# A change to a kernel

A Trainium2 kernel in Tile. Each change is traced through the code before it is run; then its result is given, and at the end why.

## The inputs

From the reference program:

~~~python
D_MODEL = 1024
BATCH = 1
SEQ = 256
DEPTH = 2
GRID_W = 64
CTX_LEN = 256
BLOCK = 128
WINDOW = 128
ROPE_THETA = 10000.0
A_HQ = 8
A_HKV = 2
A_HD = 64
B_H = 4
B_HD = 64
B_VD = 2 * B_HD
C_HQ = 8
C_HKV = 2
C_HD = 128
N_EXPERTS = 16
N_GROUPS = 4
EXPERTS_PER_GROUP = N_EXPERTS // N_GROUPS
TOP_K = 2
D_EXPERT = 512
N_EVEN = (DEPTH + 1) // 2
N_ODD = DEPTH // 2
ALPHA = (2 * DEPTH) ** 0.25
BETA = (8 * DEPTH) ** -0.25
LN_EPS = 1e-5
QK_EPS = 1e-6
SUBLN_EPS = 1e-5
EVEN_SPLITS = (A_HQ * A_HD, A_HKV * A_HD, A_HKV * A_HD, B_H * 2 * B_HD, B_H * 2 * B_HD, B_H * B_VD)
EVEN_IN = sum(EVEN_SPLITS)
EVEN_OUT = A_HQ * A_HD + B_H * B_VD
ODD_SPLITS = (C_HQ * C_HD, C_HKV * C_HD, C_HKV * C_HD)
ODD_IN = sum(ODD_SPLITS)
ODD_OUT = C_HQ * C_HD
kernel_name = 'hybrid_diffusion_window_diff_axial_moe'
_drawn_inputs = setup_inputs
def setup_inputs(seed: int = 0) -> dict:
    key = jax.random.key(seed)
    ks = jax.random.split(key, 25)
    def nrm(k, shape, s):
        return jax.random.normal(k, shape, jnp.float32) * s
    return {
        'x': nrm(ks[0], (BATCH, SEQ, D_MODEL), 1.0),
        'c': nrm(ks[1], (BATCH, D_MODEL), 1.0),
        'ctx': nrm(ks[2], (BATCH, CTX_LEN, D_MODEL), 1.0),
        'c_ctx': nrm(ks[3], (D_MODEL,), 1.0),
        'w_mod': nrm(ks[4], (DEPTH, D_MODEL, 6 * D_MODEL), 0.5 * D_MODEL ** -0.5),
        'b_mod': nrm(ks[5], (DEPTH, 6 * D_MODEL), 0.02),
        'ln_g': 1.0 + nrm(ks[6], (DEPTH, 2, D_MODEL), 0.02),
        'ln_b': nrm(ks[7], (DEPTH, 2, D_MODEL), 0.02),
        'w_in_even': nrm(ks[8], (N_EVEN, D_MODEL, EVEN_IN), D_MODEL ** -0.5),
        'w_out_even': nrm(ks[9], (N_EVEN, EVEN_OUT, D_MODEL), BETA * EVEN_OUT ** -0.5),
        'sink_logits': nrm(ks[10], (N_EVEN, A_HQ), 0.5),
        'lam_q1': nrm(ks[11], (N_EVEN, B_HD), 0.1),
        'lam_k1': nrm(ks[12], (N_EVEN, B_HD), 0.1),
        'lam_q2': nrm(ks[13], (N_EVEN, B_HD), 0.1),
        'lam_k2': nrm(ks[14], (N_EVEN, B_HD), 0.1),
        'subln_g': 1.0 + nrm(ks[15], (N_EVEN, B_VD), 0.02),
        'w_in_odd': nrm(ks[16], (N_ODD, D_MODEL, ODD_IN), D_MODEL ** -0.5),
        'w_out_odd': nrm(ks[17], (N_ODD, ODD_OUT, D_MODEL), BETA * ODD_OUT ** -0.5),
        'q_norm_g': 1.0 + nrm(ks[18], (N_ODD, C_HD), 0.02),
        'k_norm_g': 1.0 + nrm(ks[19], (N_ODD, C_HD), 0.02),
        'w_router': nrm(ks[20], (D_MODEL, N_EXPERTS), D_MODEL ** -0.5),
        'b_router': nrm(ks[21], (N_EXPERTS,), 0.01),
        'w_gate': nrm(ks[22], (DEPTH, N_EXPERTS, D_MODEL, D_EXPERT), D_MODEL ** -0.5),
        'w_up': nrm(ks[23], (DEPTH, N_EXPERTS, D_MODEL, D_EXPERT), D_MODEL ** -0.5),
        'w_down': nrm(ks[24], (DEPTH, N_EXPERTS, D_EXPERT, D_MODEL), BETA * D_EXPERT ** -0.5),
    }
def setup_inputs(seed=0):
    import zlib
    import numpy as np
    out = dict(_drawn_inputs(seed))
    spreads = {}
    factors = {'b_mod': 3.574,
     'sink_logits': 200.0,
     'lam_q1': 5.094,
     'lam_k1': 8.0,
     'lam_q2': 8.0,
     'lam_k2': 8.0,
     'subln_g': 27.693,
     'q_norm_g': 76.123,
     'k_norm_g': 79.739,
     'b_router': 3.593}
    for name, (base, spread) in spreads.items():
        noise = np.random.default_rng([zlib.crc32(name.encode()), seed]).standard_normal(out[name].shape)
        drawn = base * np.exp(spread * noise) if base else spread * noise
        out[name] = jnp.asarray(drawn.astype(out[name].dtype))
    for name, factor in factors.items():
        out[name] = (out[name] * factor).astype(out[name].dtype)
    return out
~~~

## The kernel

This version passes the check below. Parts that the changes do not touch are left out, as marked.

~~~python
import math
import numpy as np
import concourse.bass as bass
import concourse.tile as tile
from concourse import mybir
from concourse.masks import make_identity
F32 = mybir.dt.float32
F32R = mybir.dt.float32r
BF = mybir.dt.bfloat16
I32 = mybir.dt.int32
AF = mybir.ActivationFunctionType
ALU = mybir.AluOpType
AX = mybir.AxisListType
PSUM = bass.MemoryType.PSUM
DRAM = bass.MemoryType.DRAM
IOA = bass.IndirectOffsetOnAxis
NOSYNC = mybir.DependencyInfo(mybir.DependencyClass.NoSync, mybir.DependencyReason.DATA)
P = 128
D = 1024
NE = 16
ALPHA = 4.0 ** 0.25
LAM0 = 0.2
BIG = 1.0e6
NEG = -1.0e30
FAR = 8192.0
RING = 6
RING2 = 6
# ... lines 28 to 34 stand in the diff
    {"first": 13, "static": (128, 32, 64), "sorder": (1, 0, 2),
     "dyn": (256, 160, 160, 128, 96, 64, 64, 32, 32, 32, 32, 32, 32),
     "order": (8, 9, 3, 0, 12, 5, 1, 11, 2, 4, 6, 10, 7)},
    {"first": 11, "static": (32, 32, 32), "sorder": (0, 1, 2),
     "dyn": (192, 128, 96, 64, 64, 64, 32, 32, 32, 32),
     "order": (0, 7, 9, 4, 3, 2, 1, 5, 8, 6)},
)
def ndyn(l):
# ... lines 43 to 52 stand in the diff
    def add(name, a):
        nonlocal off
        a = np.ascontiguousarray(np.asarray(a, np.float32).reshape(P, -1))
        parts[name] = (len(start) - 1, off - start[-1], a)
        off += a.shape[1]
    def rope_tables(nm, hd):
        q = hd // 4
        inv = (np.float32(10000.0) ** (-np.arange(q, dtype=np.float32) / np.float32(q))).astype(np.float32)
        n = np.arange(256)
        ar = ((n // 64).astype(np.float32)[:, None] * inv).astype(np.float32)
        ac = ((n % 64).astype(np.float32)[:, None] * inv).astype(np.float32)
# ... lines 64 to 66 left out
        add(nm + "c", c.reshape(2, P, hd).transpose(1, 0, 2))
        add(nm + "s", s.reshape(2, P, hd).transpose(1, 0, 2))
    i, j = np.arange(P)[:, None], np.arange(P)[None, :]
    start.append(off)
# ... lines 71 to 74 left out
    start.append(off)
    rope_tables("r1", 128)
    start.append(off)
# ... lines 78 to 92 left out
    for R in (128, 64, 32):
        add(f"jm{R}", p[:, None] // R == np.arange(P // R)[None, :])
    for l in range(2):
        c = CAPS[l]
# ... lines 97 to 100 left out
        for r0, R in blocks_of(l):
            nj.append(np.full(P, 128 // R))
            jj.append(p // R)
# ... lines 104 to 106 left out
    start.append(off)
    return {k: (v[0], v[1], v[2].shape[1]) for k, v in parts.items()}, start, np.ascontiguousarray(arr)
def slots_of(l):
    c = CAPS[l]
# ... lines 111 to 113 left out
def blocks_of(l):
    return [b for _, _, cap in slots_of(l) for b in cut(cap)]
CL, CPART, CONST = const_layout()
SYNC = mybir.DependencyInfo(mybir.DependencyClass.Sync, mybir.DependencyReason.DATA)
class K:
    def __init__(self, tc, a):
# ... lines 120 to 124 left out
        self.rot = []
    def wdma(self, *pairs):
        for dst, src in pairs:
            i = self.nc.sync.dma_start(dst, src)
# ... lines 129 to 134 left out
    def ring_add(self, pool, n, pos=0):
        self.rot[pos:pos] = [(pool, n, f"w{pool.name}")] * n
    def ring_drop(self, pool):
        self.rot = [x for x in self.rot if x[0] is not pool]
    def wtile(self, shape):
        x = self.rot.pop(0)
        self.rot.append(x)
        pool, n, tag = x
        return pool.tile(shape, F32, name=tag, tag=tag, bufs=n)
    def wload(self, src, K, n):
        kk = 2048 // n
        ts = []
        for k in range(0, K, kk):
# ... lines 148 to 154 stand in the diff
    def phase(self, kind):
        if self.c_pp:
            self.c_pp()
        g = self.tc.tile_pool(name=f"pp{self.npp}", bufs=1, space=PSUM)
        self.npp += 1
        self.pp = g.__enter__()
        self.c_pp = lambda: g.__exit__(None, None, None)
        if kind == "attn":
            self.pmap = {"s": ("s", 2), "tr": ("tr", 2), "o": ("o", 1), "acc": ("acc", 2), "m": ("m", 1)}
        else:
            self.pmap = {"acc": ("acc", 4), "tr": ("tr", 3), "ix": ("ix", 1)} if kind == "moe0" else \
                {"acc": ("acc", 3), "tr": ("tr", 2), "ix": ("ix", 1), "c": ("c", 2)}
    def warm(self, n, role, after=None):
        nc = self.nc
        ps = self.psum([P, 512], role)
        x = self.onesb[:, None, :].to_broadcast([P, 4, P])
        for _ in range(n):
# ... lines 172 to 188 left out
    def rows(self, dst, col, n):
        nc = self.nc
        ps = self.psum([8 * n, P], "tr")
# ... lines 192 to 195 left out
        d = self.dp.tile([8 * n, P], F32, name=f"rows{self.ndr}")
# ... lines 197 to 201 left out
        ps = self.psum([8, P], "tr")
# ... lines 203 to 207 left out
        for R, v in dst.items():
# ... lines 209 to 211 left out
    def spread(self, cols, n, tag):
        pt = self.psum([8 * n, P], "tr")
        self.tr(pt, cols)
        x = self.ep.tile([8 * n, 8, P], F32, name="spr", tag=tag)
# ... lines 216 to 224 left out
    def ln_rows(self, l, i, pool, nm, tags=None):
        r = [pool.tile([P, D], F32, name=f"{nm}{j}", tag=(tags or (nm + "0", nm + "1"))[j]) for j in range(2)]
        for j, src in enumerate(("ln_g", "ln_b")):
            (self.nc.gpsimd if tags else self.nc.sync).dma_start(r[j], bass.AP(tensor=self.a[src].tensor, offset=(2 * l + i) * D, ap=[[0, P], [1, D]]))
# ... lines 229 to 236 left out
    def load(self, dst, src):
        self.nc.sync.dma_start(dst, src)
    def wload1(self, dst, src):
        self.wdma((dst, src))
# ... lines 241 to 258 left out
        ps = self.psum([P, 16], "tr")
# ... lines 260 to 273 left out
    def setup_rest(self):
# ... lines 275 to 279 left out
        for i, nm in enumerate(("ln_g", "ln_b")):
            self.load(r[32 * i:32 * i + 32], a[nm].rearrange("l i (k p) -> (l i k) p", p=P))
# ... lines 282 to 285 left out
        self.load(self.brow16, bass.AP(tensor=a["b_router"].tensor, offset=0, ap=[[0, P], [1, NE]]))
# ... lines 287 to 291 left out
    def mod_load(self, l, r, n, k0=0):
        src = self.a["w_mod"][l].rearrange("(k p) n -> p k n", p=P)
        w = [self.wload(src[:, k:k + 1, 2048 * r:2048 * r + 2048], 1, 2048) for k in range(k0, n)]
# ... lines 295 to 302 left out
    def mod_sum(self, l, r, w):
        V = self.nc.vector
        for k in range(8):
            c = self.cT[:, k, 0:1]
            for n in range(0, 2048, 1024):
                cs = slice(n, n + 1024)
                if k == 0:
                    V.tensor_scalar(w[0][:, cs], w[0][:, cs], c, None, op0=ALU.mult)
                else:
                    V.scalar_tensor_tensor(w[k][:, cs], w[k][:, cs], c, w[k - 1][:, cs], op0=ALU.mult, op1=ALU.add)
        pt = self.mod_rows(w[7:], lambda k: self.nhalf[:, 0:1].to_broadcast([P, 32]))
# ... lines 314 to 320 left out
        ps = self.psum([P, 512], "m")
# ... lines 322 to 326 left out
        pt = self.psum([P, 4, P], "m")
# ... lines 328 to 332 left out
        pt = self.mod_rows(w, lambda k: self.cT[:, k, :])
# ... lines 334 to 340 left out
    def in_cols(self, l, first):
# ... lines 342 to 344 left out
        for c in range(2):
            if first:
# ... lines 347 to 357 left out
    def split(self, hi, lo, src):
        self.nc.scalar.copy(hi, src)
        self.nc.vector.tensor_sub(lo, src, hi)
    def mm3(self, ps, xh, xl, wh, wl, first, last):
        mm = self.nc.tensor.matmul
        mm(ps, xh, wh, start=first, stop=False)
        mm(ps, xh, wl, start=False, stop=False)
        mm(ps, xl, wh, start=False, stop=last)
    def raw_T(self, dst, src, c):
        for k in range(8):
            ps = self.psum([P, 2, P], "tr")
            for t in range(2):
                self.tr(ps[:, t, :], src[:, 2 * c + t, P * k:P * k + P])
            self.nc.any.tensor_copy(dst[:, k, 256 * c:256 * c + 256], ps.rearrange("p a b -> p (a b)"))
    def affine_split(self, hh, hl, raw, s, b, c):
        nc = self.nc
        for k in range(8):
            cs = slice(256 * c, 256 * c + 256)
            r = raw[:, k, cs]
            nc.scalar.activation(hh[:, k, cs], r, AF.Identity, scale=s[:, c, k:k + 1], bias=b[:, c, k:k + 1])
# ... lines 378 to 382 left out
            nc.vector.tensor_sub(hl[:, k, cs], t, hh[:, k, cs])
    def tile_hT(self, src, t, s, b):
# ... lines 385 to 387 left out
        for g in range(2):
            ps = self.psum([P, 4, P], "tr")
            for i in range(4):
                k = 4 * g + i
                self.tr(ps[:, i, :], src[:, P * k:P * k + P])
# ... lines 393 to 397 left out
    def chunk(self, src, c0, n):
        return self.wload(src.rearrange("(k p) n -> p k n", p=P)[:, :, c0:c0 + n], 8, n)
    def split_w(self, w, n):
        kk = 2
        ts = []
        for k in range(8):
            if k % kk == 0:
                wh = self.sw.tile([P, kk, n], F32R, name="swh", tag="swh", bufs=self.nsw)
                wl = self.sw.tile([P, kk, n], F32R, name="swl", tag="swl", bufs=self.nsw)
                ts.append((wh, wl))
            self.split(wh[:, k % kk, :], wl[:, k % kk, :], w(k))
        return lambda k: [x[:, k % kk, :] for x in ts[k // kk]]
    def proj_t(self, hh, hl, tk, sw, n):
        ps = self.psum([P, n], "acc")
        for k in range(8):
            self.mm3(ps, hh[:, k, tk], hl[:, k, tk], *sw(k), k == 0, k == 7)
        return ps
    def proj_f(self, h, w, n):
        ps = self.psum([P, n], "acc")
# ... lines 417 to 434 left out
    def unit_load(self, u):
        src = self.a["w_in_even"][0].rearrange("(k p) n -> p k n", p=P)
        if u < 2:
            cs = ((256 * u, 256), (512 + 64 * u, 64), (640 + 64 * u, 64))
        else:
            cs = tuple((768 + 512 * i + 128 * (u - 2), 128) for i in range(3))
        ts = []
        for kh in range(2):
            w = self.wtile([P, 4, 384])
            o = 0
            for c, n in cs:
                self.wdma((w[:, :, o:o + n], src[:, 4 * kh:4 * kh + 4, c:c + n]))
                o += n
            ts.append(w)
        return lambda k: ts[k // 4][:, k % 4, :]
    def unit_proj(self, u, h, sw=None):
# ... lines 451 to 459 left out
        for t in range(4):
            ps = self.proj_t(*h, slice(P * t, P * t + P), sw, 384)
# ... lines 462 to 466 left out
            if A:
                nc.any.tensor_copy(z[:, 320:384], z[:, 256:320])
# ... lines 469 to 472 left out
            nc.any.tensor_copy(qk[:, :, P * t:P * t + P], pt)
        return qk, v
    def attn_load(self):
        a, ap = self.a, self.ap
        self.sink = ap.tile([P, 8], F32, name="sink")
        self.load(self.sink, bass.AP(tensor=a["sink_logits"].tensor, offset=0, ap=[[0, P], [1, 8]]))
        self.lq = self.wk.tile([P, 4, 64], F32, name="lq", tag="rp2", bufs=1)
        for i, nm in enumerate(("lam_q1", "lam_k1", "lam_q2", "lam_k2")):
            self.load(self.lq[:, i], bass.AP(tensor=a[nm].tensor, offset=0, ap=[[0, P], [1, 64]]))
# ... lines 482 to 499 left out
    def attn_a(self, part, g, qk, v, oT):
        nc, wk, sm = self.nc, self.wk, self.sm
        mk = self.mk
        k0, nk = (0, 512) if part == 0 else (256, 256)
        nkt = nk // P
        for i in range(2):
            pr = 2 * g + i
            nsk = self.nsk[:, 2 * pr:2 * pr + 2]
            for tt in range(2):
                t = 2 * part + tt
                pss = []
                st = sm.tile([P, 5, 2], F32, name="st", tag="st")
                for sd in range(2):
                    sl = slice(64 * sd, 64 * sd + 64)
                    ps = self.psum([P, nk], "s")
                    nc.tensor.matmul(ps, qk[sl, i, P * t:P * t + P], qk[sl, 2, k0:k0 + nk], start=True, stop=part == 1)
# ... lines 516 to 518 left out
                    pss.append(ps)
# ... lines 520 to 523 left out
                for sd in range(2):
                    p = wk.tile([P, nk], F32, name="pe", tag="pe", bufs=3)
                    nc.scalar.activation(p, pss[sd], AF.Exp, bias=st[:, 1, sd:sd + 1], scale=0.125,
                                         accum_out=st[:, 4, sd:sd + 1])
                    ex.append(p)
# ... lines 529 to 532 left out
                PT = []
                for sd in range(2):
# ... lines 535 to 539 left out
                    nc.any.tensor_copy(x, pt)
                    PT.append(x)
                po = self.psum([P, P], "o")
                for k in range(nkt):
                    for sd in range(2):
                        nc.tensor.matmul(po[64 * sd:64 * sd + 64, :], v[:, k0 // P + k, :], PT[sd][:, k, :],
                                         start=k == 0, stop=k == nkt - 1, tile_position=(0, 64 * sd), skip_group_check=True)
                nc.any.tensor_copy(oT[:, pr, P * t:P * t + P], po)
    def attn_b(self, part, h, qk, v, oT):
        nc, wk, sm = self.nc, self.wk, self.sm
        k0, nk = (0, 512) if part == 0 else (256, 256)
# ... lines 551 to 553 left out
        for tt in range(2):
# ... lines 555 to 557 left out
            for m in range(2):
                sl = slice(64 * m, 64 * m + 64)
                ps = self.psum([P, nk], "s")
                nc.tensor.matmul(ps, qk[sl, 0, P * t:P * t + P], qk[sl, 1, k0:k0 + nk], start=True, stop=True)
# ... lines 562 to 566 left out
                ex.append(p)
# ... lines 568 to 574 left out
            aT = wk.tile([P, nkt, P], F32, name="aT", tag="PT", bufs=4)
            nc.any.tensor_copy(aT, pt)
            po = self.psum([P, P], "o")
            for k in range(nkt):
                nc.tensor.matmul(po, aT[:, k, :], v[:, k0 // P + k, :], start=k == 0, stop=k == nkt - 1)
# ... lines 580 to 583 left out
            os_.append(ob)
        nc.vector.tensor_scalar(st[:, :, 6], st[:, :, 5], 1.0 / 128.0, None, op0=ALU.mult)
        self.rstd(st[:, :, 7], st[:, :, 6], 2, 1e-5)
        pt = self.psum([P, 2, P], "tr")
# ... lines 588 to 592 left out
    def odd_setup(self):
# ... lines 594 to 596 left out
        for i, nm in enumerate(("q_norm_g", "k_norm_g")):
            self.load(gq[:, i], bass.AP(tensor=a[nm].tensor, offset=0, ap=[[0, P], [1, P]]))
# ... lines 599 to 610 left out
    def odd(self, get_h, oT, pre):
# ... lines 612 to 620 left out
        def kv_tile(t):
# ... lines 622 to 642 left out
            nc.any.tensor_copy(kT[:, :, P * t:P * t + P], pt)
        for t in (2, 3, 0, 1):
            kv_tile(t)
        for c in range(2):
            wq = pre[1 + c]
            for t in range(2):
# ... lines 649 to 659 left out
                nc.any.tensor_copy(qT[:, 4 * c:4 * c + 4, P * t:P * t + P], pt)
        for h in range(8):
            kv = h // 4
            PT = wk.tile([P, 4, 256], F32, name="PT", tag="big", bufs=2)
            for t in range(2):
# ... lines 665 to 676 left out
                nc.any.tensor_copy(PT[:, :, P * t:P * t + P], pt)
# ... lines 678 to 680 left out
            nc.any.tensor_copy(oT[:, h, 0:256], po)
    def norm(self, z, act=False):
# ... lines 683 to 686 left out
        mv = sm.tile([P, 4], F32, name="mv", tag="mv")
        nc.vector.bn_aggr(mv[:, 0:2], bs)
        self.rstd(mv[:, 2:3], mv[:, 1:2], 1, 1e-5)
        if act:
            nc.vector.scalar_tensor_tensor(mv[:, 3:4], mv[:, 0:1], -1.0, mv[:, 2:3], op0=ALU.mult, op1=ALU.mult)
            nc.scalar.activation(z, z, AF.Identity, scale=mv[:, 2:3], bias=mv[:, 3:4])
        else:
            nc.vector.tensor_scalar(z, z, mv[:, 0:1], mv[:, 2:3], op0=ALU.subtract, op1=ALU.mult)
    def out_load(self, l):
        src = (self.a["w_out_even"], self.a["w_out_odd"])[l][0]
        src = src.rearrange("(k p) n -> p k n", p=P)
        return [self.wload(src[:, :, 512 * n:512 * n + 512], 8, 512) for n in range(2)]
    def out_proj(self, l, ts, w, oT, rows, h2d, score):
        nc, wk = self.nc, self.wkb
        for n, t in [(n, t) for n in range(2) for t in ts]:
            c = t // 2
            g1, G2, B2 = [rows[:, 3 * c + i] for i in range(3)]
            cs = slice(512 * n, 512 * n + 512)
            zs = []
            if n:
                zs.append(self.half_T(self.xs[:, t, 0:512], 0))
# ... lines 708 to 713 left out
            nc.vector.tensor_mul(y, ps, g1[:, cs])
            nc.vector.scalar_tensor_tensor(self.xs[:, t, cs], self.xs[:, t, cs], ALPHA if l == 0 else 1.0, y,
# ... lines 716 to 718 left out
            last = t == ts[-1]
            if last:
                w0 = self.warm(7, "m", mm.ins.name)
            zs.append(self.half_T(self.xs[:, t, 512:1024], 1))
            nc.vector.bn_stats(bs[:, 1], self.xs[:, t, 512:1024])
            wg, bl = self.router
            pr = self.psum([P, P], "tr")
            for k in range(8):
                j = k % 4
                nc.tensor.matmul(pr[32 * j:32 * j + 32, :], wg[:, c, k, :], zs[k // 4][:, j, :], start=k < 4, stop=k > 3,
                                 tile_position=(0, 32 * j), skip_group_check=True)
            lp = wk.tile([P, P], F32, name="lp", tag="lp", bufs=1)
            nc.scalar.copy(lp, pr)
            ps = self.psum([P, NE], "tr")
            self.routed = nc.tensor.matmul(ps, lp, self.const("sum4"), start=True, stop=True).ins.name
            mv = self.sm.tile([P, 6], F32, name="mv5", tag="mv5")
            nc.vector.bn_aggr(mv[:, 0:2], bs)
            self.rstd(mv[:, 2:3], mv[:, 1:2], 1, 1e-5)
# ... lines 737 to 748 stand in the diff
                nc.scalar.copy(self.h2s[0][:, t], h2)
                nc.vector.tensor_sub(self.h2s[1][:, t], h2, self.h2s[0][:, t])
            nc.vector.tensor_scalar(sc, sc, 1.0, None, op0=ALU.add)
            nc.vector.reciprocal(sc, sc)
            nc.vector.tensor_mul(mv[:, 4:5], mv[:, 3:4], mv[:, 2:3])
            nc.scalar.activation(z, z, AF.Identity, scale=mv[:, 2:3], bias=mv[:, 4:5])
            if last:
                i = nc.scalar.activation(self.junk, self.nhalf[:, 0:1], AF.Sigmoid)
                self.tc.add_manual_dep(i.ins, e.ins.name, NOSYNC, reason="behind the exponentials")
    def half_T(self, x, h):
        zT = self.wkb.tile([P, 4, P], F32, name="zT", tag=f"zT{h}", bufs=1)
        pt = self.psum([P, 4, P], "tr")
# ... lines 761 to 764 left out
    def mid_rows(self, l, n, pool):
# ... lines 766 to 771 left out
        self.rows(r, G, 3 * n)
        wg = pool.tile([P, n, 8, 32], F32, name=f"wg{l}")
# ... lines 774 to 776 left out
        self.nc.gpsimd.memset(wg, 0.0)
        for c in range(n):
            for i in range(2):
                x = wg[:, c, :, 0:NE] if i else self.wk0.tile([P, 8, NE], F32, name="wb", tag="cr", bufs=2)
                V.tensor_tensor(x, self.wr, G[:, 3 * c + 2 - i][:, :, None].to_broadcast([P, 8, NE]), op=ALU.mult)
                V.tensor_reduce(sb[:, c, i], x.rearrange("p k e -> p e k"), axis=AX.X, op=ALU.add)
        ps = self.psum([P, n * 2 * NE], "tr")
        self.nc.tensor.matmul(ps, self.nhalf[:, 0:1].to_broadcast([P, P]), sb.rearrange("p c i e -> p (c i e)"), start=True, stop=True)
        V.tensor_scalar(bl.rearrange("p c i e -> p (c i e)"), ps, -2.0, None, op0=ALU.mult)
        self.router = wg, bl
        return r
    def route_a(self, l, T, s, rp):
# ... lines 789 to 792 left out
        def t_(name, *shape, dt=F32):
            return rp.tile([P] + list(shape), dt, name=name)
# ... lines 795 to 838 left out
        st = CAPS[l]["first"]
# ... lines 840 to 844 left out
    def second(self, dst, o, T):
        hi = self.const("tok0", 4, 4)[:, 0:T, 2:3]
        self.nc.vector.scalar_tensor_tensor(dst, o, float(P * T), hi.to_broadcast(list(o.shape)), op0=ALU.mult, op1=ALU.add)
    def pieces(self, dst, src, tmp):
        V = self.nc.vector
        V.tensor_copy(dst(0), src)
        V.tensor_tensor(tmp, src, dst(0), op=ALU.subtract)
        V.tensor_copy(dst(1), tmp)
        V.tensor_tensor(tmp, tmp, dst(1), op=ALU.subtract)
        V.tensor_copy(dst(2), tmp)
    def gates(self, l, T, rp):
# ... lines 856 to 858 left out
        def t_(name, *shape, dt=F32):
            return rp.tile([P] + list(shape), dt, name=name)
# ... lines 861 to 868 left out
        gate = self.gp.tile([P, T, 2], F32, name=f"gate{l}")
        TT(gate, g, m1.to_broadcast([P, T, 2]), op=ALU.mult)
        if l == 0:
            self.gate = gate
            return
        gE = t_("gE", T, NE)
        TT(gE, o[0], gate[:, :, 0:1].to_broadcast([P, T, NE]), op=ALU.mult)
        TT(tmp, o[1], gate[:, :, 1:2].to_broadcast([P, T, NE]), op=ALU.mult)
# ... lines 877 to 879 left out
        st = CAPS[l]["first"]
        RH = self.rt["RH"]
        self.pieces(lambda i: RH[:, :, 0:NS, 1 + 2 * i], gE[:, :, st:st + NS], tmp[:, :, 0:NS])
    def route_b(self, l, T, rp):
# ... lines 884 to 888 left out
        st = CAPS[l]["first"]
        def t_(name, *shape, dt=F32):
            return rp.tile([P] + list(shape), dt, name=name)
# ... lines 892 to 933 left out
    def route_c(self, l, T, rp):
# ... lines 935 to 937 left out
        st = CAPS[l]["first"]
        PM, cnt, big = [self.rt[k] for k in ("PM", "cnt", "big")]
        def t_(name, *shape, dt=F32):
            return rp.tile([P] + list(shape), dt, name=name)
        cap = t_("cap", NE)
        capD = t_("capD", ND)
        V.tensor_copy(cap[:, st:st + NS], self.const(f"scap{l}"))
        TT(big, PM.rearrange("p s e -> p e s"), self.const(f"dcap{l}")[:, None, :].to_broadcast([P, ND, ND]), op=ALU.mult)
        V.tensor_reduce(capD, big, axis=AX.X, op=ALU.add)
        if st:
            V.tensor_copy(cap[:, 0:st], capD[:, 0:st])
        if st < ND:
            V.tensor_copy(cap[:, st + NS:NE], capD[:, st:ND])
        ov = t_("ov", NE)
        TT(ov, cnt[:, 0], cap, op=ALU.subtract)
# ... lines 953 to 957 left out
        self.rt.update(cap=cap, ov=ov)
    def block_index(self, l, T, slots, b, ixs):
# ... lines 960 to 962 left out
        n = sum(len(cut(cap)) for _, _, cap in slots)
        pi = self.psum([P, n, 2], "ix")
        j = 0
        for kind, i, cap in slots:
            sc = i if kind == "s" else NE - ndyn(l) + i
            for r0, R in cut(cap):
# ... lines 969 to 976 left out
        self.finish_index(l, x, y, pi, *([self.const(f"{nm}{l}")[:, b:b + n] for nm in ("nj", "jj")] if l == 0 else (None, None)))
# ... lines 978 to 990 left out
        if nj is None:
            V.tensor_scalar(y, pi[:, :, 1], FAR, None, op0=ALU.add)
            return
        w = self.sm.tile([P, pi.shape[1]], F32, name="ix", tag="ix", bufs=2)
        V.scalar_tensor_tensor(w, pi[:, :, 1], FAR, nj, op0=ALU.add, op1=ALU.mult)
        self.mark = V.tensor_tensor(y, w, jj, op=ALU.add).ins.name
    def expert_load(self, l, kind, i):
        nc, a = self.nc, self.a
        out = []
        if kind == "d":
# ... lines 1001 to 1012 stand in the diff
    def scatter(self, y, si, R, yd, NT):
# ... lines 1014 to 1038 stand in the diff
            nc.vector.tensor_mul(sg, sg, pu)
# ... lines 1040 to 1046 stand in the diff
        ps = self.psum([P, W])
        for k in range(8):
            for j in range(2 * q):
                src = gate(k) if j < q else up(k)
                jj = j % q
                nc.tensor.matmul(ps[R * j:R * j + R, :], xt[:, k, :], src[:, W * jj:W * jj + W],
                                 start=k == 0, stop=k == 7, tile_position=(0, R * j), skip_group_check=True)
        gu = ep.tile([P, W], F32, name="gu", tag="gu")
        nc.any.tensor_copy(gu, ps)
        n = W // P
        pt = self.psum([P, n, 2, q, R], "tr")
        for i in range(n):
            self.tr(pt[:, i].rearrange("p a b c -> p (a b c)"), gu[:, P * i:P * i + P])
        sg = ep.tile([P, n, q, R], F32, name="sgs", tag="sg")
        nc.scalar.activation(sg, pt[:, :, 0], AF.Sigmoid)
        nc.vector.tensor_mul(sg, sg, pt[:, :, 0])
        nc.vector.tensor_mul(aT.rearrange("p (b i) r -> p i b r", b=q), sg, pt[:, :, 1])
        return aT
    def down(self, aT, R, w, out):
        nc = self.nc
        nj = P // R
        W = D // nj
        if R == 128:
# ... lines 1070 to 1076 stand in the diff
            for k in range(4):
                for j in range(nj):
                    nc.tensor.matmul(ps[R * j:R * j + R, :], aT[:, k, :], w(k)[:, W * j:W * j + W],
                                     start=k == 0, stop=k == 3, tile_position=(0, R * j), skip_group_check=True)
            out(ps, slice(0, W))
    def rows_out(self, R):
        y = self.ep.tile([P, D * R // P], F32, name="y", tag="y")
        return y, lambda ps, cs: self.nc.any.tensor_copy(y[:, cs], ps)
    def pick(self, dd, T):
        nc = self.nc
        R = dd.shape[2]
        xt = self.ep.tile([P, 8, R], F32, name="xt", tag="xt")
        kb = min(8, 512 // R)
        for k0 in range(0, 8, kb):
            n = min(kb, 8 - k0)
            pt = self.psum([P, n, R], "tr")
            for k in range(n):
                ks = slice(P * (k0 + k), P * (k0 + k) + P)
                for t in range(T):
                    for i in range(2):
                        nc.tensor.matmul(pt[:, k, :], self.h2s[i][:, t, ks], dd[:, t, :],
                                         start=t == 0 and i == 0, stop=t == T - 1 and i == 1)
            nc.any.tensor_copy(xt[:, k0:k0 + n, :], pt)
        return xt
    def put_out(self, R, gate):
        nc, ep = self.nc, self.ep
        W = D * R // P
        yh = ep.tile([P, W], F32R, name="yh", tag="yh")
        yl = ep.tile([P, W], F32R, name="yl", tag="yl")
        def out(ps, cs):
            n = cs.stop - cs.start
            t = ep.tile([P, n], F32, name="yt", tag="yt")
            nc.vector.scalar_tensor_tensor(t, ps, gate, self.rg[R][:, cs], op0=ALU.mult, op1=ALU.mult)
            nc.scalar.copy(yh[:, cs], t)
            nc.vector.tensor_sub(yl[:, cs], t, yh[:, cs])
# ... lines 1112 to 1130 left out
    def moe(self, l, T, h2d, yd, rp, prep):
        nc = self.nc
        NT = P * T
        slots = slots_of(l)
        nb = len(blocks_of(l))
        ixs = [self.gp.tile([P, nb], I32 if l == 0 else F32, name=f"ix{i}{l}") for i in range(2)]
        b = [0]
        def onehots(blks):
            n = sum(R for _, _, R in blks)
            dd = self.sp.tile([P, T, n], F32R, name="ddr", tag="ddr", bufs=2)
            o = 0
            for sc, r0, R in blks:
                nc.vector.tensor_tensor(dd[:, :, o:o + R], self.const("iota")[:, r0:r0 + R][:, None, :].to_broadcast([P, T, R]),
                                        self.rt["Rs"][:, :, sc:sc + 1].to_broadcast([P, T, R]), op=ALU.is_equal)
                o += R
# ... lines 1146 to 1159 stand in the diff
                    self.scatter(y, z, R, yd, NT)
                    b[0] += 1
        def groups(part):
            out, n = [], 0
            for kind, i, cap in part:
                sc = i if kind == "s" else NE - ndyn(l) + i
                for j, (r0, R) in enumerate(cut(cap)):
                    if not out or n + R > P:
                        out.append([])
                        n = 0
                    out[-1].append((sc, r0, R, (kind, i) if j == 0 else None))
                    n += R
            return out
        todo, held = [], []
        def run1(grs, xt0=None, last=False):
            for g in grs:
                xt, xt0 = xt0 or self.pick(onehots([x[:3] for x in g]), T), None
                while todo:
                    step()
                o = 0
                for sc, r0, R, load in g:
                    todo.append((xt[:, :, o:o + R], R, load))
                    o += R
            while last and todo:
# ... lines 1184 to 1186 left out
        def step():
            xt, R, load = todo.pop(0)
            if load:
                self.w1 = early.pop(0) if early else self.expert_load(l, *load)
            wg, wu, wd = self.w1
            aT = self.hidden(xt, R, wg, wu)
# ... lines 1193 to 1196 left out
            self.down(aT, R, wd, out)
            held.append((y, R, x))
        def flush():
            while held:
                self.put(*held.pop(0), T)
        NS = NE - ndyn(l)
        early = [self.expert_load(l, *s[:2]) for s in slots[:NS]] if l else []
# ... lines 1204 to 1214 left out
        for lo, hi in ((NS, NS + 3), (NS + 3, NS + 8), (NS + 8, len(slots))):
            n = self.block_index(l, T, slots[lo:hi], n, ixs)
        if l:
            self.route_c(l, T, rp)
            while len(todo) > KEEP:
# ... lines 1220 to 1226 left out
    def overflow_prep(self, l, T):
# ... lines 1228 to 1231 left out
        for b in range(T):
            for t in range(T):
                nc.vector.scalar_tensor_tensor(ro[:, :, b, t], rt["rk"][:, t, :], -128.0 * b, rt["cap"], op0=ALU.add, op1=ALU.subtract)
# ... lines 1235 to 1244 left out
    def overflow(self, l, T, h2d, yd, prep):
# ... lines 1246 to 1252 left out
        with tc.If(v > 0):
# ... lines 1254 to 1256 left out
            with tc.For_i(0, NE, 1) as e, tc.tile_pool(name=f"ov{l}", bufs=2) as vp:
                fl = vp.tile([1, T], I32, name="fl")
                nc.sync.dma_start(fl, fid[bass.ds(e, 1)])
                for b in range(T):
                    fv = nc.values_load(fl[0:1, b:b + 1], min_val=0, max_val=512)
                    with tc.If(fv > 0):
                        rs = vp.tile([P, T, T], F32, name="rs")
                        nc.sync.dma_start(rs.rearrange("p b t -> p (b t)"), rod[bass.ds(e, 1)].rearrange("o p x -> (o p) x"))
                        kk = vp.tile([P, T], F32, name="kk")
                        nc.sync.dma_start(kk, k2d[bass.ds(e, 1)].rearrange("o p t -> (o p) t"))
                        rh = vp.tile([P, T, 4 + 2 * l], BF, name="rh")
                        nc.vector.tensor_copy(rh, tok)
                        if l == 0:
                            self.second(rh[:, :, 3:4], kk[:, :, None], T)
                        else:
                            k3 = vp.tile([P, T], F32, name="k3")
                            self.pieces(lambda i: rh[:, :, 1 + 2 * i], kk, k3)
# ... lines 1274 to 1279 left out
                        if l == 0:
                            self.finish_index(l, *ix, pi, None, None)
                            xg = vp.tile([P, D], F32, name="xg", bufs=1)
                            nc.vector.memset(xg, 0.0)
                            self.gather(xg, ix[0], P, h2d, NT)
                            xt = self.xgT(xg, P)
                        else:
                            self.finish_index(l, *ix, pi, None, None)
                            ddr = self.sp.tile([P, T, P], F32R, name="ddr", tag="ddr", bufs=2)
                            nc.vector.tensor_tensor(ddr, *eq, op=ALU.is_equal)
                            xt = self.pick(ddr, T)
# ... lines 1291 to 1297 stand in the diff
                                return w
                            return get
                        aT = self.hidden(xt, P, part("w_gate"), part("w_up"))
                        wd = part("w_down")
                        y, out = self.rows_out(P) if l == 0 else self.put_out(P, ix[1])
                        pss = [self.psum([P, 512]) for _ in range(2)]
                        for k in range(4):
                            w = wd(k)
                            for n in range(2):
                                nc.tensor.matmul(pss[n], aT[:, k, :], w[:, 512 * n:512 * n + 512], start=k == 0, stop=k == 3)
                        for n in range(2):
                            out(pss[n], slice(512 * n, 512 * n + 512))
# ... lines 1310 to 1319 left out
    def combine(self, t, y, rg2):
        nc = self.nc
        dg = self.wk.tile([P, 2, P], F32, name="dg", tag="kn", bufs=1)
        for k in range(2):
            nc.vector.tensor_scalar(dg[:, k], self.ident, self.gate[:, t, k:k + 1], None, op0=ALU.mult)
        for n in range(2):
            cs = slice(512 * n, 512 * n + 512)
            ps = self.psum([P, 512], "s")
            for k in range(2):
                i = nc.tensor.matmul(ps, dg[:, k], y[:, k, cs], start=k == 0, stop=k == 1)
                self.tc.add_manual_dep(i.ins, self.w0, NOSYNC, reason="behind the pause")
            nc.vector.tensor_mul(y[:, 0, cs], ps, rg2[:, t // 2, cs])
            nc.vector.tensor_add(self.xs[:, t, cs], self.xs[:, t, cs], y[:, 0, cs])
# ... lines 1333 to 1341 left out
    def even(self, h, oT, c_h, right, u0):
# ... lines 1343 to 1361 left out
        right()
# ... lines 1363 to 1366 left out
    def run(self):
        tc, nc, a = self.tc, self.nc, self.a
        def pool(name, bufs=1, side="left", **kw):
            g = tc.tile_pool(name=name, bufs=bufs, side=side, **kw)
            return g.__enter__(), lambda: g.__exit__(None, None, None)
        self.cp, c_cp = pool("cp")
        self.sm, c_sm = pool("sm", 4)
        self.wk0, c_wk0 = pool("wk0", 1)
        ring, c_ring = pool("ring")
        self.ring_add(ring, RING)
# ... lines 1377 to 1385 left out
        xsp, c_xs = pool("xs", side="right")
# ... lines 1387 to 1389 left out
        for l in range(2):
# ... lines 1391 to 1393 left out
            op, c_op = pool(f"op{l}", side="right")
            self.hp, c_hp = pool(f"hp{l}", side="right")
            if l == 0:
                self.sw, c_sw = pool(f"sw{l}", side="right")
# ... lines 1398 to 1405 left out
            def right():
                mp, c_mp = pool(f"mp{l}", side="right")
                self.wkb, c_wkb = pool(f"wk{l}b", 2, side="right")
# ... lines 1409 to 1411 left out
            if l == 0:
# ... lines 1413 to 1430 left out
                w = self.even(h, oT, c_h, right, u0)
                ts = (0, 1, 2, 3)
            else:
# ... lines 1434 to 1450 left out
                mp = right()
                self.scale_rows(2, self.ln_rows(0, 1, mp, "lnA"), ALPHA)
                ts = (0, 1)
            if l == 0:
# ... lines 1455 to 1457 left out
                self.ring_add(ring2, RING2, 2)
            ring3, c_ring3 = pool(f"ring3{l}") if RING3[l] else (None, lambda: None)
            if RING3[l]:
                self.ring_add(ring3, RING3[l], 2 + RING2)
            if l == 1:
                h2p, c_h2 = pool("h2p")
                self.h2s = [h2p.tile([P, 2, D], F32R, name=f"h2s{i}") for i in range(2)]
            self.out_proj(l, ts, w, oT, self.mid, self.h2d, self.score)
            rp, c_rp = pool(f"rp{l}")
            for c in cl:
# ... lines 1468 to 1479 stand in the diff
                xp, c_xp = pool(f"xp{l}", side="right")
                self.xg = [xp.tile([P, D], F32, name=f"xg{i}") for i in range(3)]
                for x in self.xg:
                    nc.gpsimd.memset(x, 0.0)
            else:
                self.rg = {R: fp.tile([P, D * R // P], F32, name=f"rg{R}") for R in (128, 64, 32)}
            def prep():
                r = self.ln_rows(l, 0, self.ep, "lnB", ("xt", "y") if l == 0 else ("yh", "yl"))
                if l:
                    G = self.wk0.tile([P, 1, 8], F32, name="G", tag="Gc")
                    nc.vector.tensor_copy(G[:, 0], self.mvec(l, 0, 5))
                    self.rows_cut(self.rg, G)
                return lambda mark: self.scale_rows(T, r, ALPHA, mark)
            self.moe(l, T, self.h2d, yd, rp, prep)
            if l == 0:
                G = self.wk0.tile([P, 2, 8], F32, name="G", tag="Gc")
                for c in range(2):
                    nc.vector.tensor_copy(G[:, c], self.mvec(0, c, 5))
# ... lines 1498 to 1505 stand in the diff
            if l == 0:
                w_in = a["w_in_odd"][0]
                pre = [self.chunk(w_in, 1024, 512)]
                c_xp()
            prep = self.overflow_prep(l, T)
            self.overflow(l, T, self.h2d, yd, prep)
            c_rp()
            c_ring3()
            if l == 1:
# ... lines 1515 to 1520 stand in the diff
            self.norm(self.xs[:, t, :], True)
        self.scale_rows(2, r, 1.0)
        for t in range(2):
            nc.sync.dma_start(a["out"][0][P * t:P * t + P, :], self.xs[:, t, :])
        c_wk()
        c_fp()
        c_xs()
        for c in (self.c_pp, c_ring2, c_dp, c_gp, c_ring, c_wk0, c_sm, c_cp):
            c()
_INS = ['x', 'c', 'ctx', 'c_ctx', 'w_mod', 'b_mod', 'ln_g', 'ln_b', 'w_in_even', 'w_out_even', 'sink_logits',
        'lam_q1', 'lam_k1', 'lam_q2', 'lam_k2', 'subln_g', 'w_in_odd', 'w_out_odd', 'q_norm_g', 'k_norm_g',
        'w_router', 'b_router', 'w_gate', 'w_up', 'w_down']
_OUT = (1, 256, 1024)
def build(tc, *args):
    K(tc, dict(zip(_INS + ["cst", "out"], args))).run()
def kernel(**inputs):
# ... lines 1537 to 1540 left out
    for name in _INS + ["cst"]:
        a = CONST if name == "cst" else np.ascontiguousarray(inputs[name])
        arrays[f"in_{name}_dram"] = a
        args.append(nc.dram_tensor(f"in_{name}_dram", a.shape, mybir.dt.from_np(a.dtype), kind="ExternalInput").ap())
    args.append(nc.dram_tensor("out_0_dram", _OUT, F32, kind="ExternalOutput").ap())
# ... lines 1546 to 1549 left out
~~~

## The check

Each version is built for the chip and then run in the instruction-level simulator with its race detector on. The run must end, and the outputs must be finite and agree with the reference within bounds. A version can fail by a data race, a semaphore race, a deadlock, NaN or inf, wrong values, a read of memory that it has not written, or a refusal by the build. The simulator fills memory that was never written with NaN and refuses most reads of bytes that still belong to an earlier tile. Tile gives a tile its slot at its first write; tiles of one tag take their slots in the order in which the code first writes them, while other ready work may be reordered; a deadlock over slots is found when the kernel is built. The race detector takes semaphore waits and drains, with what follows from them, as order. Queue order serves between TensorE's matmuls and transposes, except in the row-tile case below; on another engine it does not order a compute instruction's write after an earlier compute instruction's read, whatever the distance. It also counts as data races, when nothing orders them, two engines on one PSUM bank and 32-partition quadrant, reads included; two matmuls from different row tiles of one tiling mode into one bank and quadrant; and two Pool instructions in which different Q7 cores both read or both write the same 16 partitions, the cores being counted from each operand's start partition. A wait on an engine's compute instruction covers its earlier compute instructions. Most reads of SBUF or PSUM bytes last written under another tensor's name are refused, padding included.

## Change 1, to the kernel above

~~~diff
--- before.py
+++ after.py
@@ -28,7 +28,7 @@
 MODV = ((1, 1), (1, 2))
 MODS = {1: (0, 1), 2: (0, 2), 3: (1, 0), 4: (1, 1), 5: (1, 2)}
 RING3 = (2, 0)
-RING4 = 2
+HI = 4
 HOLD = 1
 KEEP = 1
 CAPS = (
@@ -43,10 +43,10 @@
     return NE - len(CAPS[l]["static"])
 def cut(cap):
     out, r = [], 0
-    while r < cap:
-        n = 128 if cap - r >= 128 else (64 if cap - r >= 64 else 32)
-        out.append((r, n))
-        r += n
+    for n in (32, 64, 128):
+        while cap - r >= n and (n == 128 or (cap - r) % (2 * n)):
+            out.append((r, n))
+            r += n
     return out
 def const_layout():
     parts, off, start = {}, 0, []
@@ -148,7 +148,10 @@
             w = self.wtile([P, kk, n])
             self.wdma((w, src[:, k:k + kk, :]))
             ts.append(w)
-        return lambda k: ts[k // kk][:, k % kk, :]
+        def get(k):
+            return ts[k // kk][:, k % kk, :]
+        get.tile = lambda k: (ts[k // kk], k % kk)
+        return get
     def psum(self, shape, role="acc", dt=F32):
         tag, bufs = self.pmap[role]
         return self.pp.tile(shape, dt, name=tag, tag=tag, bufs=bufs)
@@ -737,12 +740,15 @@
             nc.vector.tensor_scalar(mv[:, 3:4], mv[:, 0:1], -1.0, None, op0=ALU.mult)
             z = self.xs[:, t, :]
             h2 = wk.tile([P, D], F32, name="h2", tag="h2")
-            nc.vector.scalar_tensor_tensor(h2, z, mv[:, 0:1], G2, op0=ALU.subtract, op1=ALU.mult)
+            hq, rq = "p (k q) -> p q k", "p (q k) -> p q k"
+            nc.vector.scalar_tensor_tensor(h2.rearrange(hq, k=8), z.rearrange(rq, k=8), mv[:, 0:1], G2.rearrange(rq, k=8),
+                                           op0=ALU.subtract, op1=ALU.mult)
             sc = score[:, t, :]
             nc.vector.scalar_tensor_tensor(sc, bl[:, c, 1], mv[:, 3:4], ps, op0=ALU.mult, op1=ALU.add)
             nc.vector.scalar_tensor_tensor(sc, sc, mv[:, 2:3], bl[:, c, 0], op0=ALU.mult, op1=ALU.add)
             e = nc.scalar.activation(sc, sc, AF.Exp, scale=-1.0)
-            nc.vector.scalar_tensor_tensor(h2, h2, mv[:, 2:3], B2, op0=ALU.mult, op1=ALU.add)
+            nc.vector.scalar_tensor_tensor(h2.rearrange(hq, k=8), h2.rearrange(hq, k=8), mv[:, 2:3], B2.rearrange(rq, k=8),
+                                           op0=ALU.mult, op1=ALU.add)
             if l == 0:
                 nc.scalar.dma_start(h2d[P * t:P * t + P, :], h2)
             else:
@@ -1001,12 +1007,29 @@
             v = nc.sync.value_load(self.ids[0:1, i:i + 1], min_val=0, max_val=NE - 1)
         for nm in ("w_gate", "w_up", "w_down"):
             K = 4 if nm == "w_down" else 8
+            rows = "(k p)" if nm == "w_down" else "(p k)"
             if kind == "s":
-                src = a[nm][l][CAPS[l]["first"] + i].rearrange("(k p) f -> p k f", p=P)
+                src = a[nm][l][CAPS[l]["first"] + i].rearrange(f"{rows} f -> p k f", p=P)
             else:
-                src = a[nm][l][bass.ds(v, 1)].rearrange("o (k p) f -> p (o k) f", p=P)
+                src = a[nm][l][bass.ds(v, 1)].rearrange(f"o {rows} f -> p (o k) f", p=P)
             out.append(self.wload(src, K, 4096 // K))
         return out
+    def halves(self, w, K):
+        n = 4096 // K
+        kk = 1024 // n
+        done = {}
+        def get(k):
+            if k not in done:
+                k0 = k - k % kk
+                hi = self.hi.tile([P, kk, n], F32R, name="hi", tag="hi")
+                t, j0 = w.tile(k0)
+                x = t[:, j0:j0 + kk]
+                lo = x.bitcast(F32R)
+                self.split(hi, lo, x)
+                for j in range(kk):
+                    done[k0 + j] = [hi[:, j], lo[:, j]]
+            return done[k]
+        return get
     def gather(self, xg, gi, R, h2d, NT):
         return self.nc.gpsimd.indirect_dma_start(out=xg[:R, :], out_offset=None, in_=h2d[:, :], in_offset=IOA(ap=gi[:R, :], axis=0),
                                           bounds_check=NT - 1, oob_is_err=False)
@@ -1014,25 +1037,35 @@
         nj = P // R
         self.nc.gpsimd.indirect_dma_start(out=yd.rearrange("r (j w) -> (r j) w", j=nj), out_offset=IOA(ap=si, axis=0),
                                           in_=y, in_offset=None, bounds_check=2 * NT * nj - 1, oob_is_err=False)
-    def xgT(self, xg, R):
-        nc = self.nc
-        xt = self.ep.tile([P, 8, R], F32, name="xt", tag="xt")
+    def pair(self, K, nm):
+        return [self.ep.tile([P, K, P], F32R, name=f"{nm}{i}", tag=nm) for i in range(2)]
+    def take(self, x, ks, pt):
+        if isinstance(x, list):
+            self.split(x[0][:, ks], x[1][:, ks], pt)
+        else:
+            self.nc.any.tensor_copy(x[:, ks], pt)
+    def xgT(self, xg, R, two=False):
+        nc = self.nc
+        xt = self.pair(8, "xt") if two else self.ep.tile([P, 8, R], F32, name="xt", tag="xt")
         kb = min(8, 512 // R)
         for k0 in range(0, 8, kb):
             pt = self.psum([P, kb, R], "tr")
             for k in range(kb):
                 self.tr(pt[:, k, :], xg[:R, P * (k0 + k):P * (k0 + k) + P], R)
-            nc.any.tensor_copy(xt[:, k0:k0 + kb, :], pt)
+            self.take(xt, slice(k0, k0 + kb), pt)
         return xt
     def hidden(self, xt, R, gate, up):
         nc, ep = self.nc, self.ep
-        aT = ep.tile([P, 4, R], F32, name="aT", tag="aT")
+        two = isinstance(xt, list)
+        aT = self.pair(4, "aT") if two else ep.tile([P, 4, R], F32, name="aT", tag="aT")
         if R == 128:
             pg, pu = self.psum([P, 512]), self.psum([P, 512])
-            for k in range(8):
-                nc.tensor.matmul(pg, xt[:, k, :], gate(k), start=k == 0, stop=k == 7)
-            for k in range(8):
-                nc.tensor.matmul(pu, xt[:, k, :], up(k), start=k == 0, stop=k == 7)
+            for ps, w in ((pg, gate), (pu, up)):
+                for k in range(8):
+                    if two:
+                        self.mm3(ps, xt[0][:, k, :], xt[1][:, k, :], *w(k), k == 0, k == 7)
+                    else:
+                        nc.tensor.matmul(ps, xt[:, k, :], w(k), start=k == 0, stop=k == 7)
             sg = ep.tile([P, 512], F32, name="sg", tag="sg")
             nc.scalar.activation(sg, pg, AF.Sigmoid)
             nc.vector.tensor_mul(sg, sg, pg)
@@ -1040,7 +1073,7 @@
             pt = self.psum([P, 4, P], "tr")
             for k in range(4):
                 self.tr(pt[:, k, :], sg[:, P * k:P * k + P])
-            nc.any.tensor_copy(aT, pt)
+            self.take(aT, slice(0, 4), pt)
             return aT
         W = 8 * R
         q = 512 // W
@@ -1070,7 +1103,11 @@
             for n in range(2):
                 ps = self.psum([P, 512])
                 for k in range(4):
-                    nc.tensor.matmul(ps, aT[:, k, :], w(k)[:, 512 * n:512 * n + 512], start=k == 0, stop=k == 3)
+                    cs = slice(512 * n, 512 * n + 512)
+                    if isinstance(aT, list):
+                        self.mm3(ps, aT[0][:, k, :], aT[1][:, k, :], *[x[:, cs] for x in w(k)], k == 0, k == 3)
+                    else:
+                        nc.tensor.matmul(ps, aT[:, k, :], w(k)[:, cs], start=k == 0, stop=k == 3)
                 out(ps, slice(512 * n, 512 * n + 512))
         else:
             ps = self.psum([P, W])
@@ -1146,14 +1183,16 @@
             return dd
         def run(part):
             for kind, i, cap in part:
-                wg, wu, wd = self.expert_load(l, kind, i)
+                ws = wg, wu, wd = self.expert_load(l, kind, i)
                 for r0, R in cut(cap):
+                    if R == P and ws:
+                        (wg, wu, wd), ws = [self.halves(w, k) for w, k in zip(ws, (8, 8, 4))], None
                     x, z = [v[:, b[0]:b[0] + 1] for v in ixs]
                     xg = self.xg[b[0] % len(self.xg)]
                     g = self.gather(xg, x, R, h2d, NT)
                     if b[0] == HOLD:
                         self.hold = g.ins.name
-                    xt = self.xgT(xg, R)
+                    xt = self.xgT(xg, R, R == P)
                     y, out = self.rows_out(R)
                     aT = self.hidden(xt, R, wg, wu)
                     self.down(aT, R, wd, out)
@@ -1291,7 +1330,8 @@
                         def part(nm):
                             kp = 4 if nm == "w_down" else 8
                             n = 4096 // kp
-                            s = a[nm][l][bass.ds(e, 1)].rearrange("o (k p) f -> p (o k) f", p=P)
+                            rows = "(k p)" if nm == "w_down" else "(p k)"
+                            s = a[nm][l][bass.ds(e, 1)].rearrange(f"o {rows} f -> p (o k) f", p=P)
                             def get(k):
                                 w = self.ep.tile([P, n], F32, name="wv" + nm, tag="xt" if kp == 4 else "gu")
                                 nc.sync.dma_start(w, s[:, k, :])
@@ -1468,12 +1508,10 @@
                 c()
             if c_fp:
                 c_fp()
-            if l == 0:
-                ring4, c_ring4 = pool("ring4")
-                self.ring_add(ring4, RING4, len(self.rot))
             self.fp, c_fp = pool(f"fp{l}", side="right")
             fp = self.fp
             self.phase(f"moe{l}")
+            self.hi, c_hi = pool(f"hi{l}", HI, side="right") if l == 0 else (None, lambda: None)
             self.sp, c_sp = pool(f"sp{l}", 2, side="right")
             self.ep, c_ep = pool(f"ep{l}", 2, side="right")
             if l == 0:
@@ -1498,8 +1536,6 @@
                 x = self.spread(G.rearrange("p a k -> p (a k)"), 2, "y")
             self.ring_drop(ring3)
             if l == 0:
-                self.ring_drop(ring4)
-                c_ring4()
                 rg2 = self.wtile([P, 2, D])
                 for c in range(2):
                     self.spread_rows(x, c, rg2[:, c])
@@ -1515,6 +1551,7 @@
                 c_h2()
             c_ep()
             c_sp()
+            c_hi()
         self.wk, c_wk = pool("wkc", 2)
         r = self.ln_rows(1, 1, self.wk, "lnC")
         for t in range(2):
~~~

### Trace

1. Inventory of the diff, in order.
- Constants: `RING4` goes, `HI = 4` arrives.
- `cut`: block sizes now run 32, 64, 128 instead of largest first. This touches `r0`, the block order and the constants built from `blocks_of`.
- `wload`: returns `get` with an extra attribute `get.tile`.
- `out_proj`: `h2` is written with permuted columns.
- `expert_load` and overflow `part`: gate/up rows are read as `(p k)`, while `w_down` stays `(k p)`.
- `halves`: new F32R tiles under tag `hi`; the low half goes in place over the ring tile.
- `pair`, `take`, `xgT`, `hidden`, `down`: an F32R pair path on tags `xt` and `aT`, with three matmuls per k.
- `run(part)`: wraps the weights with `halves` at the first R == 128 block.
- Pools: `ring4` is removed; `hi0` is opened on the right with 4 buffers and closed after `sp`.

2. `cut`, by hand. cap 160: 160 % 64 = 32 gives (0,32); 128 % 64 = 0 ends that size; 128 % 128 = 0 skips 64; then (32,128). cap 96: (0,32),(32,64). cap 192: (0,64),(64,128). cap 256: (0,128),(128,128). cap 64, 32 and 128: one block each. Coverage is complete and block counts match the old ones. Offset 32 now goes with R = 128; `onehots`, which only layer 1 calls, slices `iota[:, r0:r0+R]`, at most up to 192. Lines 969-976, where `block_index` uses `r0`, are left out, so that use stays unverified.

3. Does the column permutation match the weights? The `h2` view `p (k q) -> p q k` puts element (q,k) at column 128k+q, and it receives `z` column 8q+k, with `G2` and `B2` read the same way. `xgT` transposes columns 128k..128k+127, so partition q of chunk k holds feature 8q+k. The weight view `(p k)` gives partition q, index k as row 8q+k. These agree. `pick` at layer 1 slices the `h2s` copies by the same `ks`, and overflow uses the same `rows`. `w_down` contracts over hidden features, whose order no hunk alters. The router takes `zs`, not `h2`, so it is untouched.

4. Is the in-place low half safe for smaller blocks of the same expert? `lo = x.bitcast(F32R)` overwrites raw weights. For cap 160 the order is 32, then 128, and `halves` is created only at the 128 block; the raw reads of the 32 block are earlier in the code, so Tile orders the `tensor_sub` write behind them. Within `split`, `scalar.copy(hi, src)` reads `x`, and `tensor_sub(lo, src, hi)` needs `hi`, so the copy has finished. The same elements are read and written one for one, in fp32 width. The new `cut` order is what closes this.

5. New operands. `take` on a pair: ScalarE copies PSUM to SBUF, then VectorE subtracts with one PSUM input and one SBUF input; the Trainium skill's PSUM page allows at most one tensor input from PSUM, and this has one. Shapes are [P,4,128] on both sides for `xt` (kb = 4) and for `aT`. The `mm3` operands are all F32R: [P,128] against [P,512]. For `w_down`, n = 1024 and kk = 1, sliced to 512, one bank. None of these is illegal.

6. Pools. `ring4` held 2 x 8 KiB. `hi` tiles are kk x n = 1024 fp32 = 4 KiB, times 4 = 16 KiB, so total growth is nil. Closing order `c_ep`, `c_sp`, `c_hi` reverses the opening order. The tag `xt` keeps 4 KiB slots, two of them, and one pair fills both. The pair of a following block waits for the matmuls of this one, which need nothing from the later block through this tag. Where `prep` holds an `xt` slot depends on lines left out.

7. How many `hi` tiles does one expert make, and how long does each live? `wg`: n = 512, kk = 1024 // 512 = 2, K = 8, hence 4 tiles, H0-H3. `wu`: 4 tiles, H4-H7. `wd`: n = 1024, kk = 1, K = 4, hence 4 tiles, H8-H11. That is 12 tiles over 4 slots. With one 128 block (static 128, caps 160 and 128), gate k = 0..7 reads H0-H3 in order; H4 takes H0's slot once gate k = 0,1 matmuls are done, and so on. There the rotation drains.

8. What of cap 256? `CAPS[0]["dyn"][0]` is 256, and `cut(256)` gives two 128 blocks. In `run`, `if R == P and ws:` wraps on the first block and sets `ws` to None; the second block keeps the same `wg, wu, wd`, whose `done` dictionaries already hold every k. So the second block allocates no `hi` tile and its gate matmuls read H0-H3 again, its up matmuls H4-H7, its down matmuls H8-H11. Each tile's release depends on all its accessors, including those of the second block.

9. Follow the slots. In block 1, gate fills four slots with H0-H3. The first up step calls `halves` for k = 0: `self.split(hi, lo, x)` first writes H4, which needs H0's slot. H0 is released only after block 2's gate matmuls for k = 0,1.

10. Could those block-2 matmuls be scheduled ahead, since other ready work may be reordered? Their output `pg2` is an `acc` tile. The `acc` order in code is pg1, pu1, d0, d1, pg2, pu2, with 4 buffers at `moe0`. First writes of one tag keep code order, so pg2 comes after pu1. The first write of pu1 is an up matmul reading H4. Thus H4 waits for the release of H0, which waits for pg2's matmuls, which wait behind pu1, which waits for H4. The cycle is closed. The `xt` pair gives a second one only for stragglers: block 2's `xt` needs block 1's `xt` slots, which are held until block 1's up matmuls have read them, and those need H4 as well.

11. Can any printed line break the cycle? `HI = 4` is passed as the pool's `bufs`, and the `hi` tile call gives no override. Nothing in `halves` drops an entry of `done`. The call of `run` over the slots sits in omitted lines, but layer 0's index tiles and slots count the 256 slot, so it is surely processed.

12. Weighing. The permutation, the in-place low half, the operands and the space all hold on the printed lines. The `block_index` use of an offset not divisible by R is unresolved. The fault met first and certain on every schedule is the `hi` slot cycle at the 256-row expert, which the build's scheduler should find before anything is simulated. The forecast is a deadlock over slots.

Verdict before the run: it deadlocks (chance of passing: 5 in 100).

### Result

The version deadlocked.

~~~text
DeadlockException: Deadlock detected!
Tile G_7354 (needed by I-7355, InstTensorCopy from kernel.py::774) is waiting for a slot of tag 'Gc' of pool 'wk0' (bufs=1); all of that tag's slots are held by G_5873.
Tile hi_4456 (needed by I-4457, InstTensorCopy from kernel.py::362) is waiting for a slot of tag 'hi' (without tag= or offset=, a tile's tag is its name) of pool 'hi0' (bufs=4); all of that tag's slots are held by hi_4420, hi_4429, hi_4438, hi_4447.
Tile wring30_4773 (needed by I-4774, InstDMACopy from kernel.py::128) is waiting for a slot of tag 'wring30' (without tag= or offset=, a tile's tag is its name) of pool 'ring30' (bufs=2); all of that tag's slots are held by wring30_4384, wring30_4386.
If the tiles on a line above must be live at the same time, raise bufs= for their tag or give some of them another tag.
  line 1583, in kernel: with tile.TileContext(nc) as tc:
~~~

## Trying a fix

Steps 8 to 10 found it: `hi_4456` is H4, and `hi_4420` to `hi_4447` are H0-H3, kept for block 2 of cap 256. The `wring30` line likely follows. Each block needs its own short-lived halves; the raw bytes are overwritten, so block 2 must reload them.

~~~diff
--- before.py
+++ after.py
@@ -1186,5 +1186,6 @@
                 ws = wg, wu, wd = self.expert_load(l, kind, i)
                 for r0, R in cut(cap):
-                    if R == P and ws:
+                    if R == P:
+                        ws = ws or self.expert_load(l, kind, i)
                         (wg, wu, wd), ws = [self.halves(w, k) for w, k in zip(ws, (8, 8, 4))], None
                     x, z = [v[:, b[0]:b[0] + 1] for v in ixs]
~~~

Each 128 block now makes 12 `hi` tiles that only its own matmuls read. Gate and up tiles drain in order, and the four down tiles, read in both `n` passes, just fill the 4 slots. No SBUF is added. The reload takes six more ring tiles of 14 slots and shifts the later rotation. Open risks are the left-out `r0` lines of `block_index`, `prep` holding an `xt` slot, and the dependencies inside `wdma`. Chance of passing: 77 in 100.

The patched version was refused by the build.

~~~text
DOES NOT COMPILE: [INTERNAL_ERROR] [NCC_INLA001] Unhandled exception with message: === BIR verification failed ===
Reason: Instruction output is consumed by FP32r matmult I-3564 but is not rounded to FP32r
Instruction: I-3525
Opcode: DMACopy
Instruction Source: (DMACopy: I-3525)Source Kernel "kernel:"File "kernel.py",line 128
Output index: 0
Argument AP:
Access Pattern: [[2048,128],[1,2048]]
Offset: 0
Memory Location: {wring2_3524}@SB<0,95328>(128x8192)#Internal DebugInfo: <wring2_3524||[128, 4, 512]>
[cut]
~~~

### A second try, on top of the first

The deadlock is gone and a fault it hid shows: `DMACopy` I-3525, line 128, fills `wring2_3524`, shape [128, 4, 512], a ring tile from `wload`, and FP32r matmul I-3564 consumes that tile. The build refuses this as not rounded to FP32r; the rest is cut. In `halves`, `lo = x.bitcast(F32R)` gives `mm3` the DMA-written tile. The `tensor_sub` over it does not satisfy the build, which still names the DMA. The change brought this line. The low half needs an F32R tile of its own, as in `split_w`. The raw weights then survive, so the reload can go, and `done` keeps only the latest group: one hi and one lo, 2 of the 4 slots. Keeping all of `w_down` for both passes over `n` would need 8 tiles.

~~~diff
--- before.py
+++ after.py
@@ -1021,9 +1021,9 @@
         def get(k):
             if k not in done:
+                done.clear()
                 k0 = k - k % kk
-                hi = self.hi.tile([P, kk, n], F32R, name="hi", tag="hi")
+                hi, lo = [self.hi.tile([P, kk, n], F32R, name=nm, tag="hi") for nm in ("hi", "lo")]
                 t, j0 = w.tile(k0)
                 x = t[:, j0:j0 + kk]
-                lo = x.bitcast(F32R)
                 self.split(hi, lo, x)
                 for j in range(kk):
@@ -1186,6 +1186,5 @@
                 ws = wg, wu, wd = self.expert_load(l, kind, i)
                 for r0, R in cut(cap):
-                    if R == P:
-                        ws = ws or self.expert_load(l, kind, i)
+                    if R == P and ws:
                         (wg, wu, wd), ws = [self.halves(w, k) for w, k in zip(ws, (8, 8, 4))], None
                     x, z = [v[:, b[0]:b[0] + 1] for v in ixs]
~~~

Every F32R weight operand now comes from a tile written only by `split`, the form `split_w` already uses. Two pairs of 4 KiB tiles fill the same 16 KiB; each pair is released by its own six or, in `down`, three matmuls, and later calls split the intact ring tile again, so no slot cycle remains there. Open are the left-out index lines using `r0`, an `xt` slot held by `prep`, and simulator bounds that neither run reached. Chance of passing: 77 in 100.

The patched version passed the check.

The run confirms that the last version builds and agrees with the reference in the simulator; the patched version was not run on a chip. The patch cures both faults. It gives up the in-place low half and the splits shared between blocks, and `down` splits `w_down` again for its second `n`. Its hunks ran only together, so none is proven alone.

## Why change 1 failed

The stated tile rules decide the first fault: a slot is freed only after all accesses to its tile, those of a later block included. Before the change there were no `hi` tiles; matmuls in both blocks read the loaded F32 ring tiles, so no later block held a slot that this block's next split needed.

The second fault has its own rule, as the build's message puts it: the output of an instruction such as this `DMACopy`, when an FP32r matmul consumes it, has to be rounded to FP32r. Here the bitcast view over the ring tile that this `DMACopy` filled with weights from a kernel input does not meet it, even with a rounding subtraction placed after the load. The F32 matmuls before the change had no such demand.

On a chip. The build stops while the instructions are being ordered, so no program exists and nothing reaches a chip.

The trace in hindsight. Steps 8 and 9 decided the first fault, and its message bears them out.

Step 10 is false where it says the `xt` pair "gives a second one only for stragglers". `ep` has 2 buffers and one pair takes both, so the second block's pair, and with it its gate matmuls, waits for the first block's up matmuls. That is a full cycle, independent of the `acc` order.

Step 4 weighed only the order of reads and writes of the in-place low half. Step 5 then said "None of these is illegal" and step 12 that the half holds; the build refused it.

Step 11 rested on left-out lines for the call of `run`; the message supports it. The doubt in steps 2 and 12 about `block_index` with an offset not divisible by R is met by the last run: the patched version keeps the new `cut` and passed the check.

To carry over. When split or converted tiles are cached for reuse by a later block, count the tiles of one tag that must be live together, those kept for the later block included, against its slots, and check the case where one expert has two full blocks. When an F32R operand is a bitcast view, look at every writer of the tile beneath it, the DMA included.
